# Reordering of the early x loads and sums of squares, the retention normalise step, and the first two w_mix_out products

A Trainium2 kernel in Tile, reviewed for correctness before it was run.

## The reference

~~~python
import jax, jax.numpy as jnp
from jax import lax
import numpy as np
D_MODEL = 2048
BATCH = 1
SEQ = 256
DEPTH = 1
N_MEM = 256
RET_HEADS = 8
RET_QK_DIM = 128
RET_V_DIM = 256
D_RET_QK = RET_HEADS * RET_QK_DIM
D_RET_V = RET_HEADS * RET_V_DIM
RET_CHUNK = 128
RNN_WIDTH = D_MODEL
RNN_BLOCKS = 16
RNN_BLOCK = RNN_WIDTH // RNN_BLOCKS
RNN_CONV = 4
RG_C = 8.0
XA_HEADS = 4
XA_HEAD_DIM = D_MODEL // XA_HEADS
D_FF = 5632
FFN_CONV = 3
ROPE_BASE = 10000.0
NORM_EPS = 1e-6
GN_EPS = 1e-5
MAX_POS_OFFSET = 1024
kernel_name = "hybrid_retention_rglru_gated_merge"
def rmsnorm(x, w):
    xf = x.astype(jnp.float32)
    y = xf * lax.rsqrt(jnp.mean(xf * xf, axis=-1, keepdims=True) + NORM_EPS)
    return (y * w.astype(jnp.float32)).astype(x.dtype)
def rotary(x, positions):
    d = x.shape[-1]
    half = d // 2
    inv_freq = ROPE_BASE ** (-jnp.arange(0, half, dtype=jnp.float32) * 2.0 / d)
    ang = positions.astype(jnp.float32)[..., None] * inv_freq
    cos = jnp.cos(ang)[:, :, None, :].astype(x.dtype)
    sin = jnp.sin(ang)[:, :, None, :].astype(x.dtype)
    x1, x2 = x[..., :half], x[..., half:]
    return jnp.concatenate([x1 * cos - x2 * sin, x2 * cos + x1 * sin], axis=-1)
def causal_dwconv(x, w, bias):
    k, c = w.shape
    y = lax.conv_general_dilated(
        x, w[:, None, :].astype(x.dtype), window_strides=(1,), padding=((k - 1, 0),),
        dimension_numbers=("NWC", "WIO", "NWC"), feature_group_count=c)
    return y + bias.astype(x.dtype)
def chunkwise_retention(q, k, v):
    dtype = v.dtype
    q = q.astype(jnp.float32)
    k = k.astype(jnp.float32)
    v = v.astype(jnp.float32)
    b, s, h, dk = q.shape
    dv = v.shape[-1]
    n = RET_CHUNK
    c = s // n
    log_gamma = jnp.log1p(-(2.0 ** (-5.0 - jnp.arange(h, dtype=jnp.float32))))
    idx = jnp.arange(n, dtype=jnp.float32)
    rel = idx[:, None] - idx[None, :]
    causal = rel >= 0
    d_intra = jnp.where(causal[None], jnp.exp(log_gamma[:, None, None] * jnp.where(causal, rel, 0.0)[None]), 0.0)
    q_decay = jnp.exp(log_gamma[None, :] * (idx[:, None] + 1.0))
    k_decay = jnp.exp(log_gamma[None, :] * (n - 1.0 - idx[:, None]))
    chunk_decay = jnp.exp(log_gamma * n)
    qc = q.reshape(b, c, n, h, dk)
    kc = k.reshape(b, c, n, h, dk)
    vc = v.reshape(b, c, n, h, dv)
    scores = jnp.einsum("bcnhd,bcmhd->bchnm", qc, kc) * d_intra
    inner = jnp.einsum("bchnm,bcmhe->bcnhe", scores, vc)
    kv = jnp.einsum("bcmhd,bcmhe->bchde", kc * k_decay[None, None, :, :, None], vc)
    def step(state, kv_c):
        return state * chunk_decay[None, :, None, None] + kv_c, state
    init = jnp.zeros((b, h, dk, dv), jnp.float32)
    _, prev = lax.scan(step, init, jnp.moveaxis(kv, 1, 0))
    prev = jnp.moveaxis(prev, 0, 1)
    cross = jnp.einsum("bcnhd,bchde->bcnhe", qc * q_decay[None, None, :, :, None], prev)
    return (inner + cross).reshape(b, s, h, dv).astype(dtype)
def head_groupnorm(x, w):
    xf = x.astype(jnp.float32)
    mu = jnp.mean(xf, axis=-1, keepdims=True)
    xc = xf - mu
    var = jnp.mean(xc * xc, axis=-1, keepdims=True)
    y = xc * lax.rsqrt(var + GN_EPS) * w.astype(jnp.float32).reshape(x.shape[2], x.shape[3])
    return y.astype(x.dtype)
def rg_lru(xr, w_a, b_a, w_x, b_x, lam):
    b, s, w = xr.shape
    xb = xr.reshape(b, s, RNN_BLOCKS, RNN_BLOCK)
    gate_r = jax.nn.sigmoid(jnp.einsum("bsgi,gij->bsgj", xb, w_a).reshape(b, s, w) + b_a)
    gate_i = jax.nn.sigmoid(jnp.einsum("bsgi,gij->bsgj", xb, w_x).reshape(b, s, w) + b_x)
    log_a = -RG_C * gate_r.astype(jnp.float32) * jax.nn.softplus(-lam.astype(jnp.float32))
    a = jnp.exp(log_a)
    u = jnp.sqrt(-jnp.expm1(2.0 * log_a)) * (gate_i * xr).astype(jnp.float32)
    def combine(left, right):
        a_l, b_l = left
        a_r, b_r = right
        return a_l * a_r, a_r * b_l + b_r
    _, hseq = lax.associative_scan(combine, (a, u), axis=1)
    return hseq.astype(xr.dtype)
def memory_cross_attention(hn, mem_n, w_q, w_k, w_v, w_o):
    b, s, _ = hn.shape
    m = mem_n.shape[1]
    q = (hn @ w_q).reshape(b, s, XA_HEADS, XA_HEAD_DIM)
    k = (mem_n @ w_k).reshape(b, m, XA_HEADS, XA_HEAD_DIM)
    v = (mem_n @ w_v).reshape(b, m, XA_HEADS, XA_HEAD_DIM)
    logits = jnp.einsum("bshd,bmhd->bhsm", q, k).astype(jnp.float32) * (XA_HEAD_DIM ** -0.5)
    p = jax.nn.softmax(logits, axis=-1).astype(v.dtype)
    o = jnp.einsum("bhsm,bmhd->bshd", p, v).reshape(b, s, D_MODEL)
    return o @ w_o
def conv_gated_ffn(hn, w_up, conv_w, conv_b, w_down):
    up = causal_dwconv(hn @ w_up, conv_w, conv_b)
    gate, val = jnp.split(up, 2, axis=-1)
    return (jax.nn.silu(gate) * val) @ w_down
def setup_inputs(seed: int = 0) -> dict:
    key = jax.random.key(seed)
    ks = jax.random.split(key, 32)
    f32 = jnp.float32
    d_in = 2 * D_RET_QK + 2 * D_RET_V + 2 * RNN_WIDTH + 2 * D_MODEL
    def dense(k, shape, fan_in, scale=1.0):
        return jax.random.normal(k, shape, f32) * (scale * fan_in ** -0.5)
    def gain(k, shape):
        return 1.0 + 0.02 * jax.random.normal(k, shape, f32)
    def bias(k, shape):
        return 0.01 * jax.random.normal(k, shape, f32)
    u = jax.random.uniform(ks[10], (DEPTH, RNN_WIDTH), f32, 0.9, 0.999)
    start = jax.random.randint(ks[2], (BATCH, 1), 0, MAX_POS_OFFSET, dtype=jnp.int32)
    return {
        "x": jax.random.normal(ks[0], (BATCH, SEQ, D_MODEL), f32),
        "mem": jax.random.normal(ks[1], (BATCH, N_MEM, D_MODEL), f32),
        "positions": start + jnp.arange(SEQ, dtype=jnp.int32)[None, :],
        "norm_mix_w": gain(ks[3], (DEPTH, D_MODEL)),
        "w_in": dense(ks[4], (DEPTH, D_MODEL, d_in), D_MODEL),
        "ret_gn_w": gain(ks[5], (DEPTH, D_RET_V)),
        "rnn_conv_w": dense(ks[6], (DEPTH, RNN_CONV, RNN_WIDTH), RNN_CONV),
        "rnn_conv_b": bias(ks[7], (DEPTH, RNN_WIDTH)),
        "rg_w_a": dense(ks[8], (DEPTH, RNN_BLOCKS, RNN_BLOCK, RNN_BLOCK), RNN_BLOCK),
        "rg_b_a": bias(ks[9], (DEPTH, RNN_WIDTH)),
        "rg_w_x": dense(ks[11], (DEPTH, RNN_BLOCKS, RNN_BLOCK, RNN_BLOCK), RNN_BLOCK),
        "rg_b_x": bias(ks[12], (DEPTH, RNN_WIDTH)),
        "rg_lambda": jnp.log(u) - jnp.log1p(-u),
        "w_proj_ret": dense(ks[13], (DEPTH, D_RET_V, D_MODEL), D_RET_V),
        "w_proj_rnn": dense(ks[14], (DEPTH, RNN_WIDTH, D_MODEL), RNN_WIDTH),
        "w_mix_out": dense(ks[15], (DEPTH, D_MODEL, D_MODEL), D_MODEL, 0.5),
        "norm_xa_w": gain(ks[16], (DEPTH, D_MODEL)),
        "norm_mem_w": gain(ks[17], (DEPTH, D_MODEL)),
        "xa_w_q": dense(ks[18], (DEPTH, D_MODEL, D_MODEL), D_MODEL),
        "xa_w_k": dense(ks[19], (DEPTH, D_MODEL, D_MODEL), D_MODEL),
        "xa_w_v": dense(ks[20], (DEPTH, D_MODEL, D_MODEL), D_MODEL),
        "xa_w_o": dense(ks[21], (DEPTH, D_MODEL, D_MODEL), D_MODEL, 0.5),
        "norm_ffn_w": gain(ks[22], (DEPTH, D_MODEL)),
        "ffn_w_up": dense(ks[23], (DEPTH, D_MODEL, 2 * D_FF), D_MODEL),
        "ffn_conv_w": dense(ks[24], (DEPTH, FFN_CONV, 2 * D_FF), FFN_CONV),
        "ffn_conv_b": bias(ks[25], (DEPTH, 2 * D_FF)),
        "ffn_w_down": dense(ks[26], (DEPTH, D_FF, D_MODEL), D_FF, 0.5),
        "final_norm_w": gain(ks[27], (D_MODEL,)),
    }
def reference(x, mem, positions, norm_mix_w, w_in, ret_gn_w, rnn_conv_w, rnn_conv_b,
              rg_w_a, rg_b_a, rg_w_x, rg_b_x, rg_lambda, w_proj_ret, w_proj_rnn, w_mix_out,
              norm_xa_w, norm_mem_w, xa_w_q, xa_w_k, xa_w_v, xa_w_o,
              norm_ffn_w, ffn_w_up, ffn_conv_w, ffn_conv_b, ffn_w_down, final_norm_w):
    b, s, _ = x.shape
    sizes = [D_RET_QK, D_RET_QK, D_RET_V, D_RET_V, RNN_WIDTH, RNN_WIDTH, D_MODEL, D_MODEL]
    offsets = [int(o) for o in np.cumsum(sizes)[:-1]]
    h = x
    for l in range(DEPTH):
        hn = rmsnorm(h, norm_mix_w[l])
        q, k, v, g_ret, xr, yr, g_a, g_b = jnp.split(hn @ w_in[l], offsets, axis=-1)
        q = rotary(q.reshape(b, s, RET_HEADS, RET_QK_DIM), positions)
        k = rotary(k.reshape(b, s, RET_HEADS, RET_QK_DIM), positions) * (RET_QK_DIM ** -0.5)
        v = v.reshape(b, s, RET_HEADS, RET_V_DIM)
        ret = head_groupnorm(chunkwise_retention(q, k, v), ret_gn_w[l]).reshape(b, s, D_RET_V)
        ret_out = jax.nn.silu(g_ret) * ret
        xr = causal_dwconv(xr, rnn_conv_w[l], rnn_conv_b[l])
        hr = rg_lru(xr, rg_w_a[l], rg_b_a[l], rg_w_x[l], rg_b_x[l], rg_lambda[l])
        rnn_out = jax.nn.gelu(yr) * hr
        merged = (jax.nn.sigmoid(g_a) * (ret_out @ w_proj_ret[l])
                  + jax.nn.sigmoid(g_b) * (rnn_out @ w_proj_rnn[l]))
        h = h + merged @ w_mix_out[l]
        hn = rmsnorm(h, norm_xa_w[l])
        mem_n = rmsnorm(mem, norm_mem_w[l])
        h = h + memory_cross_attention(hn, mem_n, xa_w_q[l], xa_w_k[l], xa_w_v[l], xa_w_o[l])
        hn = rmsnorm(h, norm_ffn_w[l])
        h = h + conv_gated_ffn(hn, ffn_w_up[l], ffn_conv_w[l], ffn_conv_b[l], ffn_w_down[l])
    return rmsnorm(h, final_norm_w)
_drawn_inputs = setup_inputs
def setup_inputs(seed=0):
    import zlib
    import numpy as np
    out = dict(_drawn_inputs(seed))
    spreads = {}
    factors = {'norm_mix_w': 7.754,
     'ret_gn_w': 8.0,
     'rnn_conv_b': 8.0,
     'rg_b_a': 39.434,
     'rg_b_x': 29.796,
     'norm_xa_w': 8.0,
     'norm_mem_w': 8.0,
     'norm_ffn_w': 20.173,
     'ffn_conv_b': 40.672,
     'final_norm_w': 7.972}
    for name, (base, spread) in spreads.items():
        noise = np.random.default_rng([zlib.crc32(name.encode()), seed]).standard_normal(out[name].shape)
        drawn = base * np.exp(spread * noise) if base else spread * noise
        out[name] = __import__('jax').numpy.asarray(drawn.astype(out[name].dtype))
    for name, factor in factors.items():
        out[name] = (out[name] * factor).astype(out[name].dtype)
    return out
~~~

## The kernel before

This version passed the check below.

Parts that the change does not touch are left out, as marked.

~~~python
from contextlib import ExitStack
import numpy as np
import concourse.bass as bass
import concourse.tile as tile
from concourse import mybir
from concourse._compat import with_exitstack
F32 = mybir.dt.float32
F32R = mybir.dt.float32r
I32 = mybir.dt.int32
U16 = mybir.dt.uint16
AF = mybir.ActivationFunctionType
ALU = mybir.AluOpType
AX = mybir.AxisListType
P = 128
D = 2048
S = 256
NT = D // P
HEADS = 8
DK = 128
DV = 256
XH = 4
XD = D // XH
FF = 5632
NF = FF // P
BW = 512
KC = 4
KH = 2
RAW_BUFS = 3
PART_BUFS = 6
AHEAD = 2
WARM = 8
URGENT = 5
FREE = 300
RG_WAIT = 3
EPS = 1e-6
GN_EPS = 1e-5
FF_PARTS = [4, 4, 3]
EARLY = [2, 2, 4, 4, 4]
O_Q, O_K, O_V, O_G = 0, 1024, 2048, 4096
O_XR, O_YR, O_GA, O_GB = 6144, 8192, 10240, 12288
C_ID, C_INVF, C_SIGN, C_DEC = 0, 128, 129, 130
C_WIDTH = 130 + HEADS * S
# ... lines 43 to 56 left out
    return c
def weight_plan():
    plan = []
    for g in range(2):
        for c in (O_Q, O_K):
            plan += [("w_in", 0, NT, c + g * BW), ("w_in", 0, NT, O_V + g * 1024 + (c == O_K) * BW)]
        plan += [("w_in", 0, NT, O_G + g * 1024 + b * BW) for b in range(2)]
    for b in range(4):
        plan += [("w_in", 0, NT, c + b * BW) for c in (O_XR, O_YR)]
    for c, w in ((O_GB, "w_proj_rnn"), (O_GA, "w_proj_ret")):
        for b in range(4):
            plan += [("w_in", 0, NT, c + b * BW), (w, 0, NT, b * BW)]
    plan += [("w_mix_out", 0, NT, b * BW) for b in range(4)]
    plan += [(w, 0, NT, b * BW) for b in range(4) for w in ("xa_w_k", "xa_w_q")]
    plan += [(w, 0, NT, b * BW) for w in ("xa_w_v", "xa_w_o") for b in range(4)]
    for kind, *a in ff_plan():
        if kind == "down":
            plan += [("ffn_w_down", a[0] * BW, 4 * a[1], b * BW) for b in range(4)]
        else:
            plan.append(("ffn_w_up", 0, NT, (0 if kind == "gate" else FF) + a[0] * BW))
    return plan
def ff_plan():
    out, b0 = [], 0
    for nb_ in FF_PARTS:
        ups = [(kind, b) for b in range(b0, b0 + nb_) for kind in ("gate", "value")]
        if b0:
            ups[1:1] = [("down",) + before]
        out += ups
        before = (b0, nb_)
        b0 += nb_
    return out + [("down",) + before]
def pieces(i, nk):
    sizes = EARLY if i < 2 else [KC] * (nk // KC)
    return [(sum(sizes[:j]), n) for j, n in enumerate(sizes)]
def weight_stream():
    out = [
        [(w, row + k * P, n, c) for k, n in pieces(i, nk)]
        for i, (w, row, nk, c) in enumerate(weight_plan())
    ]
    out[:2] = [[one for pair in zip(*out[:2]) for one in pair]]
    out[-4:-1] = [[c for o in out[-4:-1] for c in o[:-1]] + [o[-1] for o in out[-4:-1]]]
    return [one for chunks in out for one in chunks]
def weights_in_order(inputs):
    out = []
    for name, row, n, c in weight_stream():
        w = np.asarray(inputs[name])[0][row : row + n * P, c : c + BW].reshape(n, P, BW)
        out.append(w.transpose(1, 0, 2).reshape(-1))
    return np.concatenate(out)
@with_exitstack
def hybrid_layer(
    ctx: ExitStack,
    tc: tile.TileContext,
    x: bass.AP,
    mem: bass.AP,
    positions: bass.AP,
    rg_w_a: bass.AP,
    rg_w_x: bass.AP,
    final_norm_w: bass.AP,
    wall: bass.AP,
    consts: bass.AP,
    x_t: bass.AP,
    mem_t: bass.AP,
    by_feature: bass.AP,
    out: bass.AP,
):
    nc = tc.nc
    act, dve, pe, pool, sp = nc.scalar, nc.vector, nc.tensor, nc.gpsimd, nc.sync
    cp = ctx.enter_context(tc.tile_pool(name="cp", bufs=1))
    wp = ctx.enter_context(tc.tile_pool(name="wp", bufs=2))
    bp = ctx.enter_context(tc.tile_pool(name="bp", bufs=27))
    tp = ctx.enter_context(tc.tile_pool(name="tp", bufs=10))
    sp_ = ctx.enter_context(tc.tile_pool(name="sp", bufs=2))
    pm = ctx.enter_context(tc.tile_pool(name="pm", bufs=3, space=bass.MemoryType.PSUM))
    px = ctx.enter_context(tc.tile_pool(name="px", bufs=2, space=bass.MemoryType.PSUM))
    count = [0]
# ... lines 132 to 134 left out
    def big(shape, dt=F32, s="b"):
        return bp.tile(shape, dt, tag="big", name=nm(s))
    def tmp(s="t"):
        return tp.tile([P, 2, S], F32, tag="tmp", name=nm(s))
    def acc():
        return pm.tile([P, 2, BW], F32, tag="acc", name=nm("acc"))
    def small(shape=(P, 2, S)):
        return px.tile(list(shape), F32, tag="sm", name=nm("sm"))
    def load_rows(src, c, cs=slice(0, BW), t=None):
        if t is None:
            t = big([P, 2, BW], s="nat")
        rows = src[0].rearrange("(t p) d -> p t d", p=P)
        sp.dma_start(out=t[:, :, cs], in_=rows[:, :, c * BW + cs.start : c * BW + cs.stop])
        return t
    NF2 = 2 * NF
    pa = cp.tile([P, P], F32, name="pa")
    pb = cp.tile([P, 80], F32, name="pb")
    pf = cp.tile([P, 4, NF2], F32, name="pf")
    act.dma_start(out=pa[:, 0:16], in_=by_feature[:, 0:16])
    cid = cp.tile([P, C_DEC], F32, name="cid")
    ident = cid[:, C_ID : C_ID + P]
    invf = cid[:, C_INVF : C_INVF + 1]
    sign = cid[:, C_SIGN : C_SIGN + 1]
    ones = cp.tile([P, P], F32, name="ones")
    dve.memset(ones, 1.0)
    mhalf = cp.tile([P, 8], F32, name="mhalf")
    dve.memset(mhalf, -0.5)
    early = sp_.tile([P, 1], F32, tag="pt3", bufs=2, name="early")
    act.activation(early, ones[:, 0:1], AF.Identity, scale=ones[:, 1:2])
    warm = px.tile([P, 2, S], F32, tag="sm", name="warm")
    for _ in range(WARM):
        pe.matmul(warm[:, 0, 0:P], ones, ones, start=True, stop=True)
    def mm(*a, **k):
        tc.keep_in_program_order(pe.matmul(*a, **k))
    def turn_small(*a):
        tc.keep_in_program_order(pe.transpose(*a))
    plan = weight_plan()
    stream = weight_stream()
    ahead, taken, gemms = [], [0], [0]
    xin = []
    def load_x(n):
        while len(xin) < n:
            t = big([P, 2, BW], s="nat")
            rows = x[0].rearrange("(t p) d -> p t d", p=P)
            c = len(xin) * BW
            act.dma_start(out=t, in_=rows[:, :, c : c + BW])
            xin.append(t)
    at = [0]
    def prefetch(n):
        while len(ahead) < n and taken[0] < len(stream):
            i = taken[0]
            name, row, nk, c = stream[i]
            taken[0] += 1
            size = nk * P * BW
            src = wall[at[0] : at[0] + size].rearrange("(p k n) -> p k n", p=P, k=nk)
            at[0] += size
            raw = wp.tile([P, KC, BW], F32, tag="raw", bufs=RAW_BUFS, name=nm("raw"))
            k2 = row // (KH * P)
            early = i < 2 * len(EARLY)
            own = early and i % 2 == 0
            cuts = range(nk + 1) if i < 2 else range(0, nk + 1, KH) if i < 6 else (0, nk)
            if own:
                xs.load(k2 + 1)
            for a, b in zip(cuts, cuts[1:]):
                sp.dma_start(out=raw[:, a:b, :], in_=src[:, a:b, :])
                if i == 0 and a == 0:
                    sp.dma_start(out=xs.rest[0], in_=xs.rest[1])
                elif own and a == 0:
                    xs.load(k2 + nk // KH)
            if i == 7:
                sp.dma_start(out=cid, in_=consts[:, 0:C_DEC])
                sp.dma_start(out=pa[:, 16:P], in_=by_feature[:, 16:P])
                sp.dma_start(out=pb, in_=by_feature[:, P : P + 80])
            if i == 11:
                sp.dma_start(out=pf.rearrange("p a n -> p (a n)"), in_=by_feature[:, P + 80 :])
            if i in (8, 9):
                for b in (2 * i - 16, 2 * i - 15):
                    sum_squares(xin[b], ss0, b, pin=True)
            parts = []
            for k in range(0, nk, KH):
                if own:
                    xs[k2 + k // KH]
                hi = wp.tile([P, KH, BW], F32R, tag="hi", bufs=PART_BUFS, name=nm("hi"))
                lo = wp.tile([P, KH, BW], F32R, tag="lo", bufs=PART_BUFS, name=nm("lo"))
                for cs in (slice(k, k + 1), slice(k + 1, k + 2)) if i < 2 else (slice(k, k + KH),):
                    ds = slice(cs.start - k, cs.stop - k)
                    if i == 0:
                        dve.tensor_copy(hi[:, ds], raw[:, cs, :])
                    else:
                        act.copy(hi[:, ds], raw[:, cs, :])
                    dve.tensor_tensor(
                        out=lo[:, ds], in0=raw[:, cs, :], in1=hi[:, ds].bitcast(F32), op=ALU.subtract
                    )
                parts.append((hi, lo))
            ahead.append(((row, c), parts))
            if i >= 4:
                load_x(min(4, i - 3))
    pending, step = [], [0]
    def later(n, fn):
        pending.append((step[0] + n + 1, fn))
    def chunks(nk, w, row, c):
        i = gemms[0]
        assert plan[i] == (w, row, nk, c), (i, w, row, nk, c)
        gemms[0] += 1
        for k, n in pieces(i, nk):
            prefetch(1)
            (r_, c_), parts = ahead.pop(0)
            assert (r_, c_) == (row + k * P, c)
            prefetch(AHEAD)
            yield k, n, parts
            step[0] += 1
            due = [p for p in pending if p[0] <= step[0]]
            pending[:] = [p for p in pending if p[0] > step[0]]
            for _, fn in due:
                fn()
    def ended(steps):
        for a in steps:
            pass
        return a
    def steps_t(w, row, st, nk, col):
        accs = [acc(), acc()]
        first = gemms[0] == 0
        phase = 0
        for k0, n, parts in chunks(nk, w, row, col):
            last = k0 + n >= nk
            tiles = [(kk, j) for j in range(2) for kk in range(n)]
            if first and k0 == 0:
                runs = [[(t, pr, kk, j) for t in (0, 1)] for kk in range(n) for pr in range(2) for j in range(2)]
            elif last:
                runs = [[(t, pr, kk, j) for kk, j in tiles] for pr in range(2) for t in (1 - pr, pr)]
            else:
                runs = [[(t, pr, kk, j) for pr in range(2) for kk, j in tiles] for t in (phase, 1 - phase)]
                phase = 1 - phase
            for i, run in enumerate(runs):
                for t, pr, kk, j in run:
                    k = k0 + kk
                    sx = st[k // 2][:, k % 2, :]
                    part = parts[kk // KH][t][:, kk % KH, (2 * pr + j) * P : (2 * pr + j + 1) * P]
                    a = accs[pr][:, j, :]
# ... lines 274 to 277 left out
                    )
                if i + 1 == len(runs) // 2 and not last and not first and isinstance(st, Pairs):
                    st[(k0 + n) // 2 + 1]
            yield accs
    def gemm_t(*args):
        return ended(steps_t(*args))
    def products_n(o, sx, hi, lo, tt, start, stop):
        h = sx[:, tt * P : (tt + 1) * P]
# ... lines 286 to 288 left out
        mm(o, h, lo, start=False, stop=stop)
    def steps_n(w, row, st, nk, col):
        a = acc()
        for k0, n, parts in chunks(nk, w, row, col):
            for tt in range(2):
                for kk in range(n):
                    k = k0 + kk
                    hi, lo = (t[:, kk % KH, :] for t in parts[kk // KH])
                    products_n(a[:, tt, :], st[k // 2][:, k % 2, :], hi, lo, tt, k == 0, k == nk - 1)
                if tt == 0 and isinstance(st, Pairs):
                    st[min(NT, k0 + 3 * n) // 2 - 1]
            yield a
    def gemm_n(*args):
        return ended(steps_n(*args))
    def product(o, l, r, start, stop):
        for i, (a, b) in enumerate(((l[0], r[0]), (l[0], r[1]), (l[1], r[0]))):
            mm(o, a, b, start=start and i == 0, stop=stop and i == 2, skip_group_check=True)
    def halves(t, j, cs=slice(0, S)):
        return t[:, j, cs], t[:, j, S + cs.start : S + cs.stop]
    def by_dma(rows, then, wait=1):
        planes = big([P, 2, 2, BW], U16, s="pl")
        turned_ = big([P, 2, 4, S], U16, s="pt")
        words = rows.bitcast(U16).rearrange("p t (n h) -> p h t n", h=2)
        with tc.high_priority(FREE):
            for h in range(2):
                act.copy(planes[:, :, h, :], words[:, h])
        for tt in range(2):
            sp.dma_start_transpose(
                out=turned_.rearrange("p h f s -> p (h f) s")[:, :, tt * P : (tt + 1) * P],
                in_=planes[:, tt].rearrange("p h n -> p (h n)"),
            )
        def join():
            f = big([P, 4, S], s="f")
            halves_ = f.bitcast(U16).rearrange("p f (s h) -> p h f s", h=2)
            for h in range(2):
                act.copy(halves_[:, h], turned_[:, h])
            then(f)
        later(wait, join)
    def turned_rows(a, r, then, wait=1):
        rows = big([P, 2, BW], s="rows")
        with tc.high_priority(FREE):
            for tt in range(2):
                if r is None:
                    dve.tensor_copy(rows[:, tt, :], a[:, tt, :])
                else:
                    dve.tensor_scalar_mul(rows[:, tt, :], a[:, tt, :], r[:, tt : tt + 1])
        by_dma(rows, then, wait)
    def joined(a, s="j"):
        c = tmp("c")
# ... lines 338 to 342 left out
    def split_pair(src, scale=None):
        t = big([P, 2, BW], F32R, s="s")
        if scale is None:
            act.copy(t[:, :, 0:S], src)
            dve.tensor_tensor(out=t[:, :, S:BW], in0=src, in1=t[:, :, 0:S].bitcast(F32), op=ALU.subtract)
        else:
            act.mul(t[:, :, 0:S], src, scale)
            dve.scalar_tensor_tensor(
                out=t[:, :, S:BW], in0=src, scalar=scale, in1=t[:, :, 0:S].bitcast(F32),
# ... lines 352 to 354 left out
    def split_rows(a, r):
        hi, lo = (big([P, 2, BW], F32R, s="v") for _ in range(2))
        for tt in range(2):
            c = r[:, tt : tt + 1]
            act.mul(hi[:, tt, :], a[:, tt, :], c)
            dve.scalar_tensor_tensor(
                out=lo[:, tt, :], in0=a[:, tt, :], scalar=c, in1=hi[:, tt, :].bitcast(F32),
# ... lines 362 to 364 left out
    def split_cols(src, wcol):
        t = big([P, 2, BW], F32R, s="s")
        for j in range(2):
            act.activation(t[:, j, 0:S], src[:, j, :], AF.Identity, scale=wcol(j))
# ... lines 369 to 373 left out
    half_rs0 = cp.tile([P, 2], F32, name="half_rs0")
    def col(t, base):
        return lambda i: t[:, base + i : base + i + 1]
    p_mix, p_cb = col(pa, 0), col(pa, 80)
    def p_cw(i, t):
        return pa[:, 16 + i * 16 + t : 17 + i * 16 + t]
    p_xa, p_mem, p_ffn = (col(pb, b) for b in (32, 48, 64))
    rsb = cp.tile([P, S], F32, name="rsb")
    def spread_tokens(r):
        diag = tp.tile([P, S], F32, tag="tr", bufs=2, name=nm("diag"))
        for tt in range(2):
            dve.tensor_scalar_mul(diag[:, tt * P : (tt + 1) * P], ident, r[:, tt : tt + 1])
        def products():
            bc = small((P, S))
            for tt in range(2):
                cs = slice(tt * P, (tt + 1) * P)
                mm(bc[:, cs], ones, diag[:, cs], start=True, stop=True)
            act.copy(rsb, bc)
        return products
    def sum_squares(rows, ss, c, pin=False):
        for tt in range(2):
            junk = tp.tile([P, BW], F32, tag="tmp", name=nm("junk"))
            i = act.activation(junk, rows[:, tt, :], AF.Square, accum_out=ss[:, tt, c : c + 1])
            if pin:
                tc.keep_in_program_order(i)
    def sums():
        return sp_.tile([P, 2, 4], F32, tag="ss0", name=nm("ss"))
    def rstd_rows(ss):
        var = sp_.tile([P, 2], F32, tag="var", name=nm("var"))
# ... lines 403 to 405 left out
    def rsqrt_small(ap, n, scale, eps):
        v = sp_.tile([P, n], F32, tag="rv", bufs=4, name=nm("rv"))
        dve.tensor_scalar(out=v, in0=ap, scalar1=scale, scalar2=eps, op0=ALU.mult, op1=ALU.add)
        o = sp_.tile([P, n], F32, tag="ro", bufs=5, name=nm("ro"))
        pool.tensor_tensor(out=o, in0=v, in1=mhalf[:, 0:n], op=ALU.pow)
        return o
    class Pairs(list):
        def __init__(self, src, wcol, more):
            self.src, self.wcol, self.more, self.raw = src, wcol, more, []
        def load(self, n):
            while len(self.raw) < n:
# ... lines 417 to 419 left out
                if k2 == 0 and self is xs:
                    sp.dma_start(out=t[:, 0, :], in_=src[:, 0, :])
                    self.rest = (t[:, 1, :], src[:, 1, :])
                else:
                    sp.dma_start(out=t, in_=src)
                self.raw.append(t)
        def __getitem__(self, i):
            while len(self) <= i:
                k2 = len(self)
                self.load(min(NT // 2, k2 + self.more))
                self.append(split_cols(self.raw[k2], lambda j: self.wcol(2 * k2 + j)))
            return list.__getitem__(self, i)
    xs = Pairs(x_t, p_mix, 1)
    q_steps = steps_t("w_in", 0, xs, NT, O_Q)
    v_steps = steps_n("w_in", 0, xs, NT, O_V)
    for _ in EARLY[1:]:
        next(q_steps)
        next(v_steps)
    posi = big([P, S], I32, s="posi")
    sp.dma_start(out=posi, in_=positions[0].partition_broadcast(P))
    rs0 = rstd_rows(ss0)
    spread0 = spread_tokens(rs0)
# ... lines 442 to 444 left out
    cos = cp.tile([P, S], F32, name="cos")
    sin = cp.tile([P, S], F32, name="sin")
    TWO_PI = 2.0 * np.pi
# ... lines 448 to 450 left out
    MAGIC = 12582912.0
    def tables():
# ... lines 453 to 460 left out
        dve.scalar_tensor_tensor(out=red, in0=turns, scalar=-C3, in1=red, op0=ALU.mult, op1=ALU.add)
        dve.tensor_scalar(out=red, in0=red, scalar1=3.1415925, scalar2=-3.1415925, op0=ALU.min, op1=ALU.max)
        act.activation(sin, red, AF.Sin)
        dve.scalar_tensor_tensor(out=ang, in0=red, scalar=-1.0, in1=red, op0=ALU.mult, op1=ALU.max)
# ... lines 465 to 467 left out
        dve.tensor_tensor(out=cos, in0=cos, in1=rsb, op=ALU.mult)
    qjoin = [joined(t, "q") for t in next(q_steps)]
    assert next(q_steps, None) is None
    later(0, tables)
    def rotated(q):
        cb = cos[:, None, :].to_broadcast([P, 2, S])
# ... lines 474 to 481 left out
        return split_pair(ta)
    ret, words = [], []
    def split_head(h):
        f = words[h // 2][:, 2 * (h % 2) : 2 * (h % 2) + 2, :]
        ret.append(split_cols(f, lambda j: half_gn[:, 2 * h + j : 2 * h + j + 1]))
    def retain(g, qr, kr, vs, dec, gates):
        stats = sp_.tile([P, 8, 2], F32, tag="mv", name=nm("mv"))
        raws = []
        def scores(hh):
            sc = small((P, 384))
            k, q = kr[hh // 2], qr[hh // 2]
            product(sc[:, 0:S], halves(k, hh % 2, slice(0, P)), halves(q, hh % 2), True, True)
            late = slice(P, S)
            product(sc[:, S : S + P], halves(k, hh % 2, late), halves(q, hh % 2, late), True, True)
            pr_ = tp.tile([P, 384], F32, tag="pret", bufs=2, name=nm("pret"))
            dve.tensor_tensor(out=pr_[:, 0:S], in0=sc[:, 0:S], in1=dec[:, hh, :], op=ALU.mult)
            dve.tensor_tensor(out=pr_[:, S:384], in0=sc[:, S:384], in1=dec[:, hh, 0:P], op=ALU.mult)
            phi, plo = (tp.tile([P, 384], F32R, tag="tmp", name=nm("ps")) for _ in range(2))
            act.copy(phi, pr_)
            dve.tensor_tensor(out=plo, in0=pr_, in1=phi.bitcast(F32), op=ALU.subtract)
            later(0, lambda: values(hh, phi, plo))
        def values(hh, phi, plo):
            vc = slice((hh % 2) * DV, (hh % 2 + 1) * DV)
            v0, v1 = ([t[:, tt, vc] for t in vs[hh // 2]] for tt in range(2))
            p0, p1, p2 = ([t[:, c * P : (c + 1) * P] for t in (phi, plo)] for c in range(3))
            ro = small()
            product(ro[:, 0, :], p0, v0, True, True)
            product(ro[:, 1, :], p1, v0, True, False)
            product(ro[:, 1, :], p2, v1, False, True)
            bn = sp_.tile([P, 2, 6], F32, tag="bn", name=nm("bn"))
            rc = tmp("rc")
            act.copy(rc, ro)
            for tt in range(2):
                dve.bn_stats(out=bn[:, tt, :], in_=rc[:, tt, :])
                dve.bn_aggr(out=stats[:, 2 * hh + tt, :], in_=bn[:, tt, :])
            raws.append(rc)
            if hh == 3:
                normalise()
        def normalise():
            rows = [big([P, 2, BW], s="rows") for _ in range(2)]
            rstd = rsqrt_small(stats[:, :, 1], 8, 1.0, GN_EPS).rearrange("p (h t) -> p h t", t=2)
            for tt in range(2):
                dve.tensor_scalar_mul(rstd[:, :, tt], rstd[:, :, tt], rs0[:, tt : tt + 1])
            for hh in range(4):
                for tt in range(2):
                    y = raws[hh][:, tt, :]
                    dve.scalar_tensor_tensor(
                        out=y, in0=y, scalar=stats[:, 2 * hh + tt, 0:1],
                        in1=gates[hh // 2][:, tt, (hh % 2) * DV : (hh % 2 + 1) * DV],
                        op0=ALU.subtract, op1=ALU.mult,
                    )
                    act.mul(rows[hh // 2][:, tt, (hh % 2) * DV : (hh % 2 + 1) * DV], y, rstd[:, hh, tt : tt + 1])
            for i, r in enumerate(rows):
                by_dma(r, words.append, 2 + i)
        for hh in range(4):
            later(hh, lambda hh=hh: scores(hh))
    for g in range(2):
        dec = big([P, 4, S], s="dec")
        vs, turned = [], ([], [])
        for b, o in enumerate((O_Q, O_K)):
            if g + b:
                def rotate_both(f, o=turned[b]):
                    o.append(rotated(f[:, 0:2, :]))
                    later(0, lambda: o.append(rotated(f[:, 2:4, :])))
                turned_rows(gemm_n("w_in", 0, xs, NT, o + g * BW), None, rotate_both, 2 - b)
            if b == 1:
                sp.dma_start(
                    out=dec,
                    in_=consts[:, C_DEC + g * 4 * S : C_DEC + (g + 1) * 4 * S].rearrange("p (h s) -> p h s", s=S),
                )
            v = gemm_n("w_in", 0, xs, NT, O_V + g * 1024 + b * BW) if g + b else ended(v_steps)
            if g + b == 0:
                turned[0].extend(rotated(q) for q in qjoin)
            vs.append(split_rows(v, rs0))
        qr, kr = turned
        gates = []
        for b in range(2):
            a = gemm_n("w_in", 0, xs, NT, O_G + g * 1024 + b * BW)
            t = big([P, 2, BW], s="gate")
            for tt in range(2):
                act.activation(t[:, tt, :], a[:, tt, :], AF.Tanh, scale=half_rs0[:, tt : tt + 1])
            dve.scalar_tensor_tensor(out=t, in0=t, scalar=1.0, in1=a, op0=ALU.add, op1=ALU.mult)
            gates.append(t)
        retain(g, qr, kr, vs, dec, gates)
    lam = pb[:, 0:16]
    def sm16(s):
        return cp.tile([P, 16], F32, name=s)
    lt = tmp("lt")
# ... lines 570 to 590 left out
    def recur(b, rgw, xr, pr, aa, tt_, ti):
        for j in (2 * pr, 2 * pr + 1):
# ... lines 593 to 597 left out
            tr = tp.tile([P, S], F32, tag="tr", bufs=2, name=nm("tr"))
# ... lines 599 to 619 left out
    for b in range(4):
        rgw = big([P, 2, 4, P], s="rgw")
        for i, src in enumerate((rg_w_a, rg_w_x)):
            sp.dma_start(out=rgw[:, i], in_=src[0, 4 * b : 4 * b + 4].rearrange("g i j -> i g j"))
        xr = {}
        def conv_x(f, b=b, xr=xr, rgw=rgw):
            xr[0] = big([P, 4, S], s="xr")
            for j in range(4):
                t = 4 * b + j
# ... lines 629 to 636 left out
            def both(pr):
                if pr == 0:
                    three.extend(big([P, 4, S], s=n) for n in ("aa", "tt", "ti"))
                recur(b, rgw, xr[0], pr, *three)
            for pr in range(2):
                later(RG_WAIT + pr, lambda pr=pr: both(pr))
        def gelu_y(f, xr=xr):
            for pr in range(2):
                y = f[:, 2 * pr : 2 * pr + 2, :]
                y2, th = tmp("y2"), tmp("yt")
                act.activation(y2, y, AF.Square)
                dve.tensor_scalar(out=y2, in0=y2, scalar1=0.044715 * K0, scalar2=K0, op0=ALU.mult, op1=ALU.add)
                dve.tensor_tensor(out=y2, in0=y2, in1=y, op=ALU.mult)
                act.activation(th, y2, AF.Tanh)
                dve.scalar_tensor_tensor(out=y, in0=th, scalar=1.0, in1=y, op0=ALU.add, op1=ALU.mult)
            for pr in range(2):
                o = tmp("rn")
                cs = slice(2 * pr, 2 * pr + 2)
                dve.tensor_tensor(out=o, in0=xr[0][:, cs, :], in1=f[:, cs, :], op=ALU.mult)
                rnn.append(split_pair(o, 0.5))
        turned_rows(gemm_n("w_in", 0, xs, NT, O_XR + b * BW), rs0, conv_x)
        turned_rows(gemm_n("w_in", 0, xs, NT, O_YR + b * BW), rs0, gelu_y, 4 if b < 3 else 3)
    def gated(c0, w, st, b, o):
        a = gemm_n("w_in", 0, xs, NT, c0 + b * BW)
        t = tp.tile([P, 2, BW], F32, tag="sig", bufs=2, name=nm("sig"))
        for tt in range(2):
            act.activation(t[:, tt, :], a[:, tt, :], AF.Tanh, scale=half_rs0[:, tt : tt + 1])
        z = gemm_n(w, 0, st, NT, b * BW)
        dve.scalar_tensor_tensor(out=o, in0=t, scalar=1.0, in1=z, op0=ALU.add, op1=ALU.mult)
        return o
    merged = []
    def turn_merged(f):
        for pr in range(2):
            merged.append(split_pair(f[:, 2 * pr : 2 * pr + 2, :], 0.5))
    mb = [gated(O_GB, "w_proj_rnn", rnn, b, big([P, 2, BW], s="mb")) for b in range(4)]
    for h in range(HEADS):
        later(h // 2, lambda h=h: split_head(h))
    for b in range(4):
        m = gated(O_GA, "w_proj_ret", ret, b, big([P, 2, BW], s="m"))
        dve.tensor_add(m, m, mb[b])
        by_dma(m, turn_merged)
    hrow = [load_rows(x, c) for c in range(4)]
    mnat = [load_rows(mem, c) for c in range(4)]
    ms = Pairs(mem_t, p_mem, 3)
    def residual(w, st, out, wcol, steps=None):
        ss = sums()
        for b in range(4):
            if steps:
                steps(b)
            h = hrow[b]
            dve.tensor_add(h, h, gemm_n(w, 0, st, NT, b * BW))
            squares(h, ss, b)
            by_dma(hrow[b], lambda f, b=b: turn(f, b, out, wcol))
        return ss
    def turn(f, b, out, wcol):
        for pr in range(2):
            out.append(split_cols(f[:, 2 * pr : 2 * pr + 2, :], lambda j: wcol(4 * b + 2 * pr + j)))
    def squares(y, ss, i):
        for tt in range(2):
            square(y[:, tt, :], ss[:, tt, i : i + 1])
    def square(y, o):
        junk = tp.tile([P, BW], F32, tag="tmp", name=nm("junk"))
        act.activation(junk[:, 0 : y.shape[1]], y, AF.Square, accum_out=o)
    rsms = []
    def memory_steps(b):
        if b == 1:
            ss = sums()
            for c in range(4):
                sum_squares(mnat[c], ss, c)
            rsms.append(rstd_rows(ss))
        if b == 3:
            ms.load(2)
            for k2 in range(4):
                later(k2, lambda k2=k2: ms[k2])
    h1s = []
    ss1 = residual("w_mix_out", merged, h1s, p_xa, memory_steps)
    lscale = sp_.tile([P, 2], F32, tag="ls", name="lscale")
    dve.tensor_scalar_mul(lscale, rstd_rows(ss1), float(XD**-0.5))
    pTs, done = [], [0]
    def softmax(q, k):
        lg = small()
        for tt in range(2):
            for i in range(4):
                product(
                    lg[:, tt, :], halves(q[i // 2], i % 2, slice(tt * P, (tt + 1) * P)),
                    halves(k[i // 2], i % 2), i == 0, i == 3,
                )
        mx, nb, sm, rsm = (sp_.tile([P, 2], F32, tag=f"sx{i}", name=nm("sx")) for i in range(4))
# ... lines 725 to 733 left out
        for tt in range(2):
            dve.tensor_scalar_mul(pr_[:, tt, :], pr_[:, tt, :], rsm[:, tt : tt + 1])
        later(1, lambda: transpose_probs(pr_))
    def transpose_probs(pr_):
        t = small()
# ... lines 739 to 741 left out
        if done[0] == len(pTs):
            two = tp.tile([P, 2, BW], F32, tag="sig", bufs=2, name=nm("pT"))
# ... lines 744 to 749 left out
    def key_query(b):
        ks = []
        turned_rows(gemm_n("xa_w_k", 0, ms, NT, b * BW), rsms[0], lambda f: ks.extend(split_block(f)))
        def query(f):
            qs = split_block(f)
            later(1, lambda: softmax(qs, ks))
        turned_rows(gemm_n("xa_w_q", 0, h1s, NT, b * BW), None, query)
    for b in range(XH):
        key_query(b)
    osp = []
    def attend(b, v):
        phi, plo = (tp.tile([P, 2, S], F32R, tag="tmp", name=nm("ps")) for _ in range(2))
        act.copy(phi, pTs[b])
        dve.tensor_tensor(out=plo, in0=pTs[b], in1=phi.bitcast(F32), op=ALU.subtract)
        for pr in range(2):
# ... lines 765 to 772 left out
            act.copy(oc, o)
            osp.append(split_pair(oc))
    for b in range(XH):
        v = split_rows(gemm_n("xa_w_v", 0, ms, NT, b * BW), rsms[0])
        later(0, lambda b=b, v=v: attend(b, v))
    h2s = []
    ss2 = residual("xa_w_o", osp, h2s, p_ffn)
# ... lines 780 to 790 left out
    def conv_up(c0, b, dst, then):
        def turned(f):
            conv(f, c0 // P + 4 * b, dst)
            then()
        turned_rows(gemm_n("ffn_w_up", 0, h2s, NT, c0 + b * BW), rs2, turned)
    def gate_up(gt, vl, hid):
        for pr in range(2):
# ... lines 798 to 801 left out
            dve.tensor_tensor(out=o, in0=o, in1=vl[:, cs, :], op=ALU.mult)
            hid.append(split_pair(o, 0.5))
    class Hidden:
        def __init__(self, hid, b0):
# ... lines 806 to 808 left out
    def down(b0, hid, n, final):
        steps = [steps_n("ffn_w_down", b0 * BW, hid, n, b * BW) for b in range(3 if final else 4)]
        if final:
            for st in steps:
                for _ in range(n // KC - 1):
                    next(st)
        for b, st in enumerate(steps):
            h = hrow[b]
            dve.tensor_add(h, h, ended(st))
            if final:
                finish(b)
        if final:
            last_down(b0, hid, n, 3)
    def last_down(b0, hid, n, b):
# ... lines 823 to 825 left out
        for tt in range(2):
            for c in range(2):
# ... lines 828 to 833 left out
                junk = tp.tile([P, S], F32, tag="tr", bufs=2, name=nm("junk"))
# ... lines 835 to 838 left out
            part = sp_.tile([P, 1], F32, tag="pt3", bufs=2, name=nm("pt3"))
# ... lines 840 to 842 left out
            for c in (1, 0, 3, 2):
# ... lines 844 to 848 left out
                elif c == 1:
                    dve.tensor_scalar_mul(y, y, r)
                else:
                    act.mul(y, y, r)
                queue = act if c == 2 else sp
                queue.dma_start(out=out[0, tt * P : (tt + 1) * P, c * BW : (c + 1) * BW], in_=y)
    ss3 = sp_.tile([P, 2, 5], F32, tag="ss3", bufs=1, name="ss3")
# ... lines 856 to 861 left out
    for kind, b, *n in ff_plan():
        if kind == "gate":
            gts[b] = big([P, 4, S], s="fg")
            conv_up(0, b, gts[b], lambda: None)
        elif kind == "value":
            vl = big([P, 4, S], s="fv")
            conv_up(FF, b, vl, lambda b=b, vl=vl: gate_up(gts[b], vl, hid.setdefault(b, [])))
        else:
            final = b + n[0] == NF // 4
            if final:
                wfin = []
                for i in range(2):
                    t = big([P, 2, BW], s="wf")
                    sp.dma_start(
                        out=t.rearrange("p a n -> p (a n)"),
                        in_=final_norm_w[i * 1024 : (i + 1) * 1024].partition_broadcast(P),
                    )
                    wfin.append(t)
            down(b, Hidden(hid, b), 4 * n[0], final)
_INS = ["x", "mem", "positions", "rg_w_a", "rg_w_x", "final_norm_w"]
_BY_FEATURE = [
# ... lines 883 to 885 left out
def kernel(**inputs):
# ... lines 887 to 893 left out
    for name in ("x", "mem"):
        by_feature = given[name][0].T.reshape(NT, P, S)
        given[name + "_t"] = np.ascontiguousarray(by_feature.transpose(1, 0, 2))
    columns = [np.asarray(inputs[name]).reshape(-1, P).T for name in _BY_FEATURE]
    given["by_feature"] = np.ascontiguousarray(np.concatenate(columns, axis=1))
    for name, a in given.items():
        arrays[f"in_{name}"] = a
        args.append(
            nc.dram_tensor(f"in_{name}", a.shape, mybir.dt.from_np(a.dtype), kind="ExternalInput").ap()
        )
    args.append(nc.dram_tensor("out_0", (1, S, D), F32, kind="ExternalOutput").ap())
# ... lines 905 to 909 left out
~~~

## The change

The change smooths three busy places of the layer. The row-major x loads move from the ScalarE queue to the SP queue, where they take a fixed place among the weight chunks, and the constants and sums of squares that follow move later in the stream. The retention rows are scaled two heads at a time in separate deferred steps. The first two w_mix_out products run their first three chunks before either needs the last merged block, so the transpose of that block is hidden behind matmuls.

~~~diff
--- before.py
+++ after.py
@@ -87,15 +87,19 @@
     return out + [("down",) + before]
 def pieces(i, nk):
     sizes = EARLY if i < 2 else [KC] * (nk // KC)
     return [(sum(sizes[:j]), n) for j, n in enumerate(sizes)]
+def in_turn(products):
+    return [c for o in products for c in o[:-1]] + [o[-1] for o in products]
 def weight_stream():
     out = [
         [(w, row + k * P, n, c) for k, n in pieces(i, nk)]
         for i, (w, row, nk, c) in enumerate(weight_plan())
     ]
     out[:2] = [[one for pair in zip(*out[:2]) for one in pair]]
-    out[-4:-1] = [[c for o in out[-4:-1] for c in o[:-1]] + [o[-1] for o in out[-4:-1]]]
+    out[-4:-1] = [in_turn(out[-4:-1])]
+    mix = [c[0][0] for c in out].index("w_mix_out")
+    out[mix : mix + 2] = [in_turn(out[mix : mix + 2])]
     return [one for chunks in out for one in chunks]
 def weights_in_order(inputs):
     out = []
     for name, row, n, c in weight_stream():
@@ -176,9 +180,9 @@
         while len(xin) < n:
             t = big([P, 2, BW], s="nat")
             rows = x[0].rearrange("(t p) d -> p t d", p=P)
             c = len(xin) * BW
-            act.dma_start(out=t, in_=rows[:, :, c : c + BW])
+            sp.dma_start(out=t, in_=rows[:, :, c : c + BW])
             xin.append(t)
     at = [0]
     def prefetch(n):
         while len(ahead) < n and taken[0] < len(stream):
@@ -200,16 +204,18 @@
                 if i == 0 and a == 0:
                     sp.dma_start(out=xs.rest[0], in_=xs.rest[1])
                 elif own and a == 0:
                     xs.load(k2 + nk // KH)
-            if i == 7:
+            if i >= 5:
+                load_x(min(4, i - 4))
+            if i == 8:
                 sp.dma_start(out=cid, in_=consts[:, 0:C_DEC])
                 sp.dma_start(out=pa[:, 16:P], in_=by_feature[:, 16:P])
                 sp.dma_start(out=pb, in_=by_feature[:, P : P + 80])
-            if i == 11:
+            if i == 13:
                 sp.dma_start(out=pf.rearrange("p a n -> p (a n)"), in_=by_feature[:, P + 80 :])
-            if i in (8, 9):
-                for b in (2 * i - 16, 2 * i - 15):
+            if i in (9, 10):
+                for b in (2 * i - 18, 2 * i - 17):
                     sum_squares(xin[b], ss0, b, pin=True)
             parts = []
             for k in range(0, nk, KH):
                 if own:
@@ -226,10 +232,8 @@
                         out=lo[:, ds], in0=raw[:, cs, :], in1=hi[:, ds].bitcast(F32), op=ALU.subtract
                     )
                 parts.append((hi, lo))
             ahead.append(((row, c), parts))
-            if i >= 4:
-                load_x(min(4, i - 3))
     pending, step = [], [0]
     def later(n, fn):
         pending.append((step[0] + n + 1, fn))
     def chunks(nk, w, row, c):
@@ -517,9 +521,8 @@
             raws.append(rc)
             if hh == 3:
                 normalise()
         def normalise():
-            rows = [big([P, 2, BW], s="rows") for _ in range(2)]
             rstd = rsqrt_small(stats[:, :, 1], 8, 1.0, GN_EPS).rearrange("p (h t) -> p h t", t=2)
             for tt in range(2):
                 dve.tensor_scalar_mul(rstd[:, :, tt], rstd[:, :, tt], rs0[:, tt : tt + 1])
             for hh in range(4):
@@ -529,11 +532,17 @@
                         out=y, in0=y, scalar=stats[:, 2 * hh + tt, 0:1],
                         in1=gates[hh // 2][:, tt, (hh % 2) * DV : (hh % 2 + 1) * DV],
                         op0=ALU.subtract, op1=ALU.mult,
                     )
-                    act.mul(rows[hh // 2][:, tt, (hh % 2) * DV : (hh % 2 + 1) * DV], y, rstd[:, hh, tt : tt + 1])
-            for i, r in enumerate(rows):
-                by_dma(r, words.append, 2 + i)
+            def two_heads(i):
+                rows = big([P, 2, BW], s="rows")
+                for hh in (2 * i, 2 * i + 1):
+                    for tt in range(2):
+                        c = (hh % 2) * DV
+                        act.mul(rows[:, tt, c : c + DV], raws[hh][:, tt, :], rstd[:, hh, tt : tt + 1])
+                by_dma(rows, words.append, 4)
+            for i in range(2):
+                later(i, lambda i=i: two_heads(i))
         for hh in range(4):
             later(hh, lambda hh=hh: scores(hh))
     for g in range(2):
         dec = big([P, 4, S], s="dec")
@@ -673,19 +682,24 @@
         later(h // 2, lambda h=h: split_head(h))
     for b in range(4):
         m = gated(O_GA, "w_proj_ret", ret, b, big([P, 2, BW], s="m"))
         dve.tensor_add(m, m, mb[b])
-        by_dma(m, turn_merged)
+        by_dma(m, turn_merged, 1 if b < 3 else 3)
     hrow = [load_rows(x, c) for c in range(4)]
     mnat = [load_rows(mem, c) for c in range(4)]
     ms = Pairs(mem_t, p_mem, 3)
     def residual(w, st, out, wcol, steps=None):
         ss = sums()
+        products = [steps_n(w, 0, st, NT, b * BW) for b in range(4)]
         for b in range(4):
             if steps:
                 steps(b)
+                if b == 0:
+                    for one in products[:2]:
+                        for _ in range(NT // KC - 1):
+                            next(one)
             h = hrow[b]
-            dve.tensor_add(h, h, gemm_n(w, 0, st, NT, b * BW))
+            dve.tensor_add(h, h, ended(products[b]))
             squares(h, ss, b)
             by_dma(hrow[b], lambda f, b=b: turn(f, b, out, wcol))
         return ss
     def turn(f, b, out, wcol):
~~~

## The check

The check is the build for the chip, then a run in the instruction-level simulator with its race detector on. The run must end, and the outputs must be finite and agree with the reference within bounds. The ways it can end:

A. it passes
B. a data race: two accesses to the same memory (SBUF, PSUM or DRAM) that nothing orders, a PSUM bank conflict among them
C. a semaphore race: a wait that different increments can meet, or an increment or clear that is not ordered with a wait and can change what the wait sees
D. deadlock or hang: instructions wait on each other for ever, whether the build finds the cycle, the simulator stops, or the run times out
E. NaN or inf turns up in an output or on the way
F. wrong values: finite, but they differ from the reference by more than the check allows
G. a read of memory that was never written or still holds another tile's data, or an access out of bounds
H. the build refuses the kernel: no space, an operand or instruction that the hardware rules do not allow, or a check of the builder such as low-precision accumulation
I. the chip stops the program with an error

## The review, before the run

**Least trusted: the sums of squares against `rs0`.**
- `sum_squares(xin[b], ss0, b, pin=True)` runs inside `prefetch`, keyed on stream index `i`. Before, `i in (8, 9)` filled columns 0–3 of `ss0`. Now `i in (9, 10)` does: i=9 fills columns 0 and 1, i=10 fills columns 2 and 3.
- The consumer `rs0 = rstd_rows(ss0)` has not moved. It stands after `for _ in EARLY[1:]: next(q_steps); next(v_steps)`.
- `EARLY` has five entries, so this loop takes 4 q chunks and 4 v chunks, stream indices 0 to 7.
- In `chunks`, the first `prefetch(1)` takes i=0. After the pop, `prefetch(AHEAD)` with `AHEAD = 2` takes i=1 and 2. Each later pop takes one more. After popping chunk n, indices up to n+2 have been issued.
- After chunk 7 the last index issued is therefore 9. The old code just fitted. The new code leaves i=10 for the pop of chunk 8, which happens in `qjoin = [... next(q_steps)]`, after `rs0` and `spread_tokens(rs0)`.
- In program order `rstd_rows` therefore reads all of `ss0` `[P, 2, 4]` while columns 2 and 3 have no writer. Tile keeps program order between conflicting accesses: it sees the late accumulator writes as writes after a read and will not move them forward.
- `ss0` appears to be the first tile of its tag. The lines left out around it leave little room for a memset. Its unwritten half should be the simulator's NaN fill.
- The row reduction then gives NaN, the `pow` on GpSimd keeps it, and `rs0` spreads it to `diag`, `rsb`, `cos`, `sin`, `split_rows(v, rs0)` and everything after.
- The tile already has writers in columns 0 and 1, so the build has no evident reason to refuse it. The failure should appear as NaN at the first statistics instruction.

**x loads.** `load_x(min(4, i - 4))` loads tile 0 at i=5 and tile 3 at i=8. Each is loaded before its square at i=9 or 10. The queue change is ordered by Tile. "big" holds about 8 xs pairs, 2 xin and `posi` at that point, well below 27.

**Constants.** `cid`, `pa[:, 16:P]` and `pb` load at i=8, issued on the pop of chunk 6, before `spread_tokens` reads `ident`. `pf` at i=13 is needed only in the FFN. Safe.

**Weight order.** `in_turn` gives p0 c0–c2, p1 c0–c2, p0 c3, p1 c3. `residual` consumes exactly that: three `next` on each, then `ended`. `weights_in_order` uses the same stream. The generators are lazy, so `gemms[0]` still meets mix 0, 1, 2, 3 in order. The asserts hold.

**merged.** Let s be the step when block 3 calls `by_dma(..., 3)`; its join is due at s+4. After p0's three chunks the step is s+2. p1's second and third `next` make it s+3 and s+4, so the join runs before p1 c2. The first chunks need only `merged[0..5]`; p0 c3 needs `merged[6..7]`, which exist by then. Safe.

**PSUM.** `acc` has 3 slots of 2 banks, and `sm` has 2 of one bank: 8 banks. The mix pair holds two accumulators, and deferred work uses `small`. The two groups lie in different banks. Safe.

**Residual joins.** hrow 0's join is due two steps after p0 ends, which is the end of p1. `h1s` keeps its order. The xa_w_o call runs as before.

**normalise.** Four `raws` stay alive one or two more steps among 10 "tmp" slots. `rstd` stays in one of 5 "ro" slots. `words.append` keeps its order, since both halves wait 4, and `split_head` comes many chunks later. Rows are allocated later than before, so no deadlock is visible.

**Race, semaphores, dtypes.** Every new access goes through Tile; operand shapes and dtypes are unchanged.

The remaining doubt is how the unwritten read is reported: as NaN on the way, or as an uninitialised read.

Chances: A 4%, B 1%, C 1%, D 3%, E 51%, F 3%, G 35%, H 1%, I 1%.

Forecast: E.

## The result

The version read memory that it had not written, or went out of bounds.

~~~text
RuntimeError: Attempt to read data for sbuf tensor ss_1_98 (id: 15) accessed memory that's partially uninitialized
~~~

## The repair

A later version passed the same check. Against the failing version:

~~~diff
--- before.py
+++ after.py
@@ -207,20 +207,20 @@
                     xs.load(k2 + nk // KH)
             if i >= 5:
                 load_x(min(4, i - 4))
             if i == 8:
                 sp.dma_start(out=cid, in_=consts[:, 0:C_DEC])
                 sp.dma_start(out=pa[:, 16:P], in_=by_feature[:, 16:P])
                 sp.dma_start(out=pb, in_=by_feature[:, P : P + 80])
             if i == 13:
                 sp.dma_start(out=pf.rearrange("p a n -> p (a n)"), in_=by_feature[:, P + 80 :])
-            if i in (9, 10):
-                for b in (2 * i - 18, 2 * i - 17):
+            if i in (8, 9):
+                for b in (2 * i - 16, 2 * i - 15):
                     sum_squares(xin[b], ss0, b, pin=True)
             parts = []
             for k in range(0, nk, KH):
                 if own:
                     xs[k2 + k // KH]
                 hi = wp.tile([P, KH, BW], F32R, tag="hi", bufs=PART_BUFS, name=nm("hi"))
                 lo = wp.tile([P, KH, BW], F32R, tag="lo", bufs=PART_BUFS, name=nm("lo"))
                 for cs in (slice(k, k + 1), slice(k + 1, k + 2)) if i < 2 else (slice(k, k + KH),):
                     ds = slice(cs.start - k, cs.stop - k)
~~~

## Why

**The lines at fault.** The change moves the sums of squares from `if i in (8, 9):` to `if i in (9, 10):`, with `for b in (2 * i - 18, 2 * i - 17):`. The reader, `rs0 = rstd_rows(ss0)`, stays where it was, after the loop `for _ in EARLY[1:]:`.

**The count.** `EARLY = [2, 2, 4, 4, 4]` has five entries, so the loop runs four trips. Each trip calls `next(q_steps)` and `next(v_steps)`. That pops eight chunks, stream indices 0 to 7.

In `chunks`, the first call does `prefetch(1)`, which builds index 0, then pops it. `prefetch(AHEAD)` with `AHEAD = 2` then builds indices 1 and 2. Each later pop leaves one chunk in `ahead`, and `prefetch(AHEAD)` builds one more. After the pop of chunk n, indices up to n + 2 have been traced. After chunk 7 the last is 9.

**What is written by then.** Index 9 gives b = 0 and 1, so `accum_out=ss[:, tt, c : c + 1]` has filled columns 0 and 1 for both `tt`. Index 10, which fills columns 2 and 3, is traced at the pop of chunk 8. That happens in `qjoin = [joined(t, "q") for t in next(q_steps)]`, which stands after `rs0`.

**The message.** `rstd_rows` therefore reads a `[P, 2, 4]` tile of which four of eight floats per partition have a writer. The simulator refused that read: "accessed memory that's partially uninitialized". Tile orders conflicting accesses as they are traced, so the later squares come after the read, and no wait can bring them before it. The name `ss_1_98` fits `name=nm("ss")` in `sums()`. The other tiles from `sums()` get all four columns before `rstd_rows` is called on them.

**Why the earlier version passed.** With `i in (8, 9)`, columns 0 and 1 were traced at index 8 and columns 2 and 3 at index 9. Index 9 was the last one available, so there was no slack for a shift by one.

**The repair.** It restores `if i in (8, 9):` and `for b in (2 * i - 16, 2 * i - 15):`. All four columns are again traced before `rstd_rows`. The new place of the x loads still suits it: `load_x(min(4, i - 4))` stands earlier in the same pass and has loaded all four tiles by i = 8, so `xin[0]` to `xin[3]` exist in time. This cures the order; it does not merely fill the tile to quiet the check.

**What is not involved.** Those two lines are the whole repair. The x loads on `sp`, the loads at i = 8 and i = 13, `in_turn`, the split of `normalise`, the wait of 3 for `turn_merged` and the paired w_mix_out products all remain in a version that passed.

**Not settled.** The body of `rstd_rows`, the line that makes `ss0` and the body of `nm` are left out. The exact instruction that was refused, and the link from the printed name to `ss0`, are therefore inferred.

## On a chip

Yes, by the code's own order, though no run on a chip is shown. The read comes before half of the sums exist, so `rs0` would be computed from whatever those SBUF bytes held, and everything scaled by it would be wrong. Waits alone would not help, because the late squares are traced after the read.

## The review in hindsight

The review named the cause, the tile and the unwritten columns with the right count, but forecast E instead of G.

The step that went wrong is "Its unwritten half should be the simulator's NaN fill", followed by "The failure should appear as NaN at the first statistics instruction". It assumed that the read would be let through and would yield a NaN result. The run shows the read itself being refused.

The review's own finding, an instruction that reads columns with no earlier writer, is the wording of case G. The first thing to go wrong is the read, and NaN could only follow from it. It saw the doubt ("how the unwritten read is reported") and gave G 35%, but put the consequence ahead of the read.



## What to carry to other kernels

When work hangs on an index inside a prefetch routine, count the highest index traced before each consumer of its results: here the index of the last chunk popped plus the look-ahead, 7 + 2 = 9. A shift by one can push a producer past its reader when the old placement used the last available index. Tile orders conflicting accesses as traced, so it cannot repair a consumer that stands before its producer in the code. For a tile filled column by column, check that every column has a writer before the first whole-tile read; here a read that took in the unwritten part of a tile was enough for the simulator to stop.
